# A change to a kernel

A Trainium2 kernel in Tile. Each change is traced through the code before it is run; then its result is given, and at the end why.

## The inputs

From the reference program:

~~~python
D_MODEL = 1024
BATCH = 1
SEQ = 256
DEPTH = 2
N_MIXERS = 2
N_RET_LAYERS = (DEPTH + N_MIXERS - 1) // N_MIXERS
N_SB_LAYERS = DEPTH // N_MIXERS
PLE_DIM = 256
D_FF = 2816
FFN_RES_WEIGHT = 0.5
RET_HEADS = 4
RET_DK = D_MODEL // RET_HEADS
RET_QK = RET_HEADS * RET_DK
RET_DV = 2 * RET_DK
RET_V = RET_HEADS * RET_DV
RET_IN = 2 * RET_QK + 2 * RET_V
RET_CHUNK = 128
ROPE_BASE = 10000.0
GN_EPS = 1e-5
SB_HEADS = 8
SB_DH = D_MODEL // SB_HEADS
SB_WIDTH = SB_HEADS * SB_DH
SB_IN = 3 * SB_WIDTH
SB_BLOCK = 128
N_NORMS = 8
RMS_EPS = 1e-6
CONV_WIDTH = D_MODEL
CONV_K = 3
N_HEADS = 16
HEAD_DIM = D_MODEL // N_HEADS
ATTN_WIDTH = N_HEADS * HEAD_DIM
MOBA_BLOCK = 256
MOBA_TOPK = 3
Q_CHUNK = 64
N_CONV_LAYERS = (DEPTH + 1) // 2
N_ATTN_LAYERS = DEPTH // 2
EPS = 1e-6
NEG = -1e30
_drawn_inputs = setup_inputs
def setup_inputs(seed=0):
    out = dict(first_inputs(seed))
    for name, value in second_inputs(seed + 1).items():
        if name != "x":
            out[name + "_2"] = value
    return out
def setup_inputs(seed=0):
    import zlib
    import numpy as np
    out = dict(_drawn_inputs(seed))
    spreads = {}
    factors = {'norm_g_2': 5.584, 'q_norm_g_2': 8.0, 'k_norm_g_2': 8.0}
    for name, (base, spread) in spreads.items():
        noise = np.random.default_rng([zlib.crc32(name.encode()), seed]).standard_normal(out[name].shape)
        drawn = base * np.exp(spread * noise) if base else spread * noise
        out[name] = __import__('jax').numpy.asarray(drawn.astype(out[name].dtype))
    for name, factor in factors.items():
        out[name] = (out[name] * factor).astype(out[name].dtype)
    return out
~~~

## The kernel

This version passes the check below. Parts that the changes do not touch are left out, as marked.

~~~python
from contextlib import ExitStack
import numpy as np
import concourse.bass as bass
import concourse.tile as tile
from concourse import mybir
from concourse._compat import with_exitstack
F32 = mybir.dt.float32
F32R = mybir.dt.float32r
BF16 = mybir.dt.bfloat16
AF = mybir.ActivationFunctionType
ALU = mybir.AluOpType
AX = mybir.AxisListType
PSUM = bass.MemoryType.PSUM
P = 128
S = 256
D = 1024
KB = D // P
FF = 2816
FC = 256
NCH = FF // FC
# ... lines 21 to 42 left out
class Weights:
# ... lines 44 to 46 left out
        self.raw = []
# ... lines 48 to 58 left out
            raw = self.raw_pool.tile([P, PIECE], F32, name=f"raw{j}", tag="raw", bufs=N_RAW)
# ... lines 60 to 65 left out
        raw = self.raw[j // 2][:, (j % 2) * HALF:(j % 2) * HALF + HALF]
        hi = self.hi_pool.tile([P, HALF], F32R, name=f"hi{j}", tag="hi", bufs=N_HALF)
# ... lines 68 to 96 left out
    def free(self, half):
        self.lag.append((self.clock, half.idx))
    def take(self, n):
        self.taken += 2 * n
        return self.half[self.taken - 2 * n:self.taken]
@with_exitstack
def tile_kernel(ctx, tc, A, stop=99):
# ... lines 104 to 107 left out
    wp_raw = ctx.enter_context(tc.tile_pool(name="wraw", bufs=N_RAW))
    wp_hi = ctx.enter_context(tc.tile_pool(name="whi", bufs=N_HALF))
    wp_lo = ctx.enter_context(tc.tile_pool(name="wlo", bufs=N_HALF))
    hp = ctx.enter_context(tc.tile_pool(name="hp", bufs=1))
    st = ctx.enter_context(tc.tile_pool(name="stat", bufs=6))
    acc = ctx.enter_context(tc.tile_pool(name="acc", bufs=4, space=PSUM))
    mmp = ctx.enter_context(tc.tile_pool(name="mm", bufs=2, space=PSUM))
    trp = ctx.enter_context(tc.tile_pool(name="tr", bufs=2, space=PSUM))
    def proj(w, c0):
        return [
            [(lambda r: r.rearrange("p (k n) -> p k n", k=4),
              w[kh * 512:(kh + 1) * 512, c0:c0 + 512].rearrange("(k p) n -> p k n", p=P))]
            for kh in range(2)
        ]
    def pair(wa, ca, wb, cb):
        return [
            [(lambda r, s=s: r.rearrange("p (k s n) -> p k s n", k=4, s=2)[:, :, s, :],
              w[kh * 512:(kh + 1) * 512, c:c + 256].rearrange("(k p) n -> p k n", p=P))
             for s, (w, c) in enumerate(((wa, ca), (wb, cb)))]
            for kh in range(2)
        ]
    def rows(w, r0):
        return [[(lambda r: r.rearrange("p (k n) -> p k n", k=2),
                  w[r0:r0 + 256, :].rearrange("(k p) n -> p k n", p=P))]]
    specs = []
    def ffn_specs(i, b):
        wg, wu, wd = A["ffn_w_gate"][i, b], A["ffn_w_up"][i, b], A["ffn_w_down"][i, b]
        gu = lambda c: pair(wg, c * FC, wu, c * FC)
        dn = lambda c: rows(wd, c * FC)
        out = gu(0)
        for c in range(1, NCH):
            out += gu(c) + dn(c - 1)
        return out + dn(NCH - 1)
    def ret_specs():
        w, wo = A["ret_w_in"][0], A["ret_w_out"][0]
# ... lines 143 to 152 stand in the diff
        for c in range(0, 1024, 256):
            out += pair(w, c, w, 1024 + c)
        out += proj(w, 2560)
        out += sum((rows(wo, 256 * r) for r in range(4)), [])
        return out
    def ple_specs(i):
        return rows(A["ple_w_proj"][i], 0) + proj(A["ple_w_gate"][i], 0) + proj(A["ple_w_gate"][i], 512)
    def conv_specs():
        w, wo = A["conv_w_in_2"][0], A["conv_w_out_2"][0]
        out = []
        for hf in range(2):
            for blk in (1, 2, 3, 0):
                out += proj(w, 1024 * blk + 512 * hf)
        return out + sum((rows(wo, 256 * r) for r in range(4)), [])
    def moba_specs():
        w, wo = A["attn_w_in_2"][0], A["attn_w_out_2"][0]
        out = proj(w, 3072) + proj(w, 3584) + proj(w, 2048)
        for c in range(0, 1024, 256):
            out += pair(w, c, w, 1024 + c)
        out += proj(w, 2560)
        return out + sum((rows(wo, 256 * r) for r in range(4)), [])
# ... lines 174 to 185 left out
    W = Weights(tc, wp_raw, wp_hi, wp_lo, specs)
# ... lines 187 to 253 left out
    def row_gain(i, n):
        gB = hp.tile([P, D], F32, name=f"gB{i}_{n}", tag="gB")
# ... lines 256 to 261 left out
    def mean_square(src, scale=1.0 / 32.0, name="ms"):
# ... lines 263 to 266 left out
    X = [None, None]
    R = [None, None]
    def prep(t, row):
        xh = hp.tile([P, KB, P], F32R, name=f"xh{t}", tag=f"xh{t}")
        xl = hp.tile([P, KB, P], F32R, name=f"xl{t}", tag=f"xl{t}")
        tr = [trp.tile([P, 4, P], F32, name="trx", tag="tr") for _ in range(2)]
        for kb in range(KB):
            nc.tensor.transpose(tr[kb % 2][:, kb // 2, :], h[t][:, kb * P:(kb + 1) * P], ident)
        split_gain([(xh[:, kb, :], xl[:, kb, :], tr[kb % 2][:, kb // 2, :], GT[:, kb, row:row + 1])
                    for kb in range(KB)])
        ms = mean_square(h[t])
        e = st.tile([P, 1], F32, name="mse", tag="mse")
        nc.gpsimd.tensor_scalar(e, ms, RMS_EPS, None, ALU.add)
        X[t] = (xh, xl)
        R[t] = power(e, name="rstd")
    def split_gain(blocks):
        for hi, lo, src, g in blocks:
            nc.scalar.activation(hi, src, AF.Copy, scale=g)
            nc.vector.scalar_tensor_tensor(lo, src, g, hi.bitcast(F32), ALU.mult, ALU.subtract)
    def mm3(ps, xh, xl, wh, wl, first, last):
        nc.tensor.matmul(ps, xh, wh, start=first, stop=False)
        nc.tensor.matmul(ps, xh, wl, start=False, stop=False)
        nc.tensor.matmul(ps, xl, wh, start=False, stop=last)
    def unit(t, hs, ps=None, kbs=range(KB), hooks=()):
        if ps is None:
            ps = mmp.tile([P, 512], F32, name="mm", tag="mm")
        xh, xl = X[t]
        for kb in kbs:
            p = hs[kb // 2]
            c = slice((kb % 2) * 512, (kb % 2) * 512 + 512)
            mm3(ps, xh[:, kb, :], xl[:, kb, :], p.hi[:, c], p.lo[:, c], kb == 0, kb == KB - 1)
            if t == 1 and kb % 2:
                W.free(p)
            W.tick(3)
            for at, f in hooks:
                if at == kb:
                    f()
        return ps
    def split_copy(dst_h, dst_l, src):
        nc.scalar.activation(dst_h, src, AF.Copy)
# ... lines 307 to 313 stand in the diff
                for k in range(2):
                    yh, yl = lhs(k)
# ... lines 316 to 321 stand in the diff
            return
        for k in range(2):
            yh, yl = lhs(k)
            for hf in range(2):
                nc.tensor.matmul(ac[hf], yh, hs[k].hi[:, cols[hf]], start=first and k == 0, stop=False)
                nc.tensor.matmul(ac[hf], yh, hs[k].lo[:, cols[hf]], start=False, stop=False)
            W.tick(4)
            for hf in range(2):
                nc.tensor.matmul(ac[hf], yl, hs[k].hi[:, cols[hf]], start=False, stop=False)
            if free:
                W.free(hs[k])
            W.tick(2)
    def add_normed(t, src, gB, weight):
        ms, sg = [], []
        for hf in range(2):
            ms.append(mean_square(src[hf], scale=1.0 / (32.0 * weight), name=f"pms{hf}"))
            s = hp.tile([P, 512], F32, name="post", tag="post", bufs=2)
            nc.vector.tensor_tensor(s, src[hf], gB[:, hf * 512:hf * 512 + 512], ALU.mult)
            sg.append(s)
        e = st.tile([P, 1], F32, name="pmse", tag="pmse")
        nc.gpsimd.tensor_scalar(e, ms[0], ms[1], RMS_EPS / weight ** 2, ALU.add, ALU.add)
        r = power(e, name="prstd")
        for hf in range(2):
            c = slice(hf * 512, hf * 512 + 512)
            nc.vector.scalar_tensor_tensor(h[t][:, c], sg[hf], r, h[t][:, c], ALU.mult, ALU.add)
    def ffn(i, b, gB, nxt, emb=None):
        row = i * 8 + 4 * b
        with tc.tile_pool(name="ffn", bufs=2) as fp:
            gup, dnp, hid, hT, mms = {}, {}, {}, {}, {}
            accs = [new_acc(), new_acc()]
            if emb is not None:
                ple_load(emb, fp)
            def GU(c, t, kbs=range(KB), hooks=()):
                if c not in gup:
                    gup[c] = W.take(2)
                ps = mms[t] = unit(t, gup[c], None if kbs[0] == 0 else mms[t], kbs, hooks)
                if kbs[-1] != KB - 1:
                    return
                sg = fp.tile([P, FC], F32, name="sg", tag="sg")
                nc.scalar.activation(sg, ps[:, 0:FC], AF.Silu, scale=R[t])
                hd = fp.tile([P, FC], F32, name="hid", tag="hid", bufs=4)
                nc.vector.scalar_tensor_tensor(hd, ps[:, FC:2 * FC], R[t], sg, ALU.mult, ALU.mult)
                hid[c, t] = hd
                idle()
            def T(c, ts):
                n = len(ts)
                tr = trp.tile([P, 2 * n, P], F32, name="trh", tag="tr")
                for m, t in enumerate(ts):
                    for k in range(2):
                        nc.tensor.transpose(tr[:, 2 * m + k, :], hid[c, t][:, k * P:(k + 1) * P], ident)
                hh = fp.tile([P, 4, P], F32R, name="hh", tag="hh", bufs=2)
                hl = fp.tile([P, 4, P], F32R, name="hl", tag="hl", bufs=2)
# ... lines 374 to 385 stand in the diff
            for c in range(1, L):
                if c == 6 and emb is not None:
                    ple_prep()
                GU(c, 0)
# ... lines 390 to 409 stand in the diff
    def retention(gB, nxt):
        row = 2
        with tc.tile_pool(name="ret", bufs=1) as rp:
# ... lines 413 to 418 left out
            accs = [new_acc(), new_acc()]
            cr, sr = [None, None], [None, None]
            rot, qk = {}, {}
            V, G, Y, YT = {}, {}, {}, {}
            def rope_scale(t):
                cr[t] = rp.tile([P, P], F32, name=f"cr{t}")
                sr[t] = rp.tile([P, P], F32, name=f"sr{t}")
                nc.vector.tensor_scalar(cr[t], cosT[:, t, :], R[t], None, ALU.mult)
                nc.vector.tensor_scalar(sr[t], sinT[:, t, :], R[t], None, ALU.mult)
            def QK(hd, t, pieces, hooks=()):
                ps = unit(t, pieces, hooks=hooks)
                if hd == 0:
                    rope_scale(t)
                pv = ps.rearrange("p (s n) -> p s n", s=4)
                a = rp.tile([P, 2, 2, P], F32, name="ra", tag="ra", bufs=2)
                b = rp.tile([P, 2, 2, P], F32, name="rb", tag="rb")
                cb = cr[t].rearrange("p (o n) -> p o n", o=1).broadcast_to([P, 4, P])
                sb = sr[t].rearrange("p (o n) -> p o n", o=1).broadcast_to([P, 4, P])
                nc.vector.tensor_tensor(a.rearrange("p x s n -> p (x s) n"), pv, cb, ALU.mult)
                nc.vector.tensor_tensor(b.rearrange("p x s n -> p (x s) n"), pv, sb, ALU.mult)
                nc.vector.tensor_tensor(a[:, :, 0, :], a[:, :, 0, :], b[:, :, 1, :], ALU.subtract)
                nc.vector.tensor_tensor(a[:, :, 1, :], a[:, :, 1, :], b[:, :, 0, :], ALU.add)
                rot[t] = a
            def QKT(hd, t):
                if t == 0:
                    qk[hd] = (rp.tile([P, 4, S], F32R, name="qkh", tag="qkh"),
                              rp.tile([P, 4, S], F32R, name="qkl", tag="qkl"))
                tr = trp.tile([P, 4, P], F32, name="trq", tag="tr")
                for k in range(4):
                    nc.tensor.transpose(tr[:, k, :], rot[t][:, k // 2, k % 2, :], ident)
                c = slice(t * P, t * P + P)
                split_copy(qk[hd][0][:, :, c], qk[hd][1][:, :, c], tr)
            def VU(hd, t, pieces):
                ps = unit(t, pieces)
                vh = rp.tile([P, 512], F32R, name=f"vh{t}", tag=f"vh{t}")
                vl = rp.tile([P, 512], F32R, name=f"vl{t}", tag=f"vl{t}")
# ... lines 455 to 462 stand in the diff
            def SC(hd):
                ps = mmp.tile([P, 384], F32, name="sT", tag="mm")
                qh, ql = qk[hd]
                for j, (o, i) in enumerate(((slice(0, 256), slice(0, 256)), (slice(256, 384), slice(128, 256)))):
                    js = slice(j * P, j * P + P)
                    for kb in range(2):
                        mm3(ps[:, o], qh[:, 2 + kb, js], ql[:, 2 + kb, js], qh[:, kb, i], ql[:, kb, i],
                            kb == 0, kb == 1)
                a = rp.tile([P, 384], F32, name="pa", tag="pa")
                ph = rp.tile([P, 384], F32R, name="ph", tag="ph")
                pl = rp.tile([P, 384], F32R, name="pl", tag="pl")
                nc.vector.tensor_tensor(a, ps, decs[hd], ALU.mult)
                nc.scalar.activation(ph, a, AF.Copy)
                nc.vector.tensor_tensor(pl, a, ph.bitcast(F32), ALU.subtract)
                return ph, pl
            def OO(hd, t, pp):
                ps = mmp.tile([P, 512], F32, name="oR", tag="mm")
                ph, pl = pp
                terms = [(0, 0)] if t == 0 else [(128, 0), (256, 1)]
                for n, (c, j) in enumerate(terms):
                    mm3(ps, ph[:, c:c + P], pl[:, c:c + P], V[j][0], V[j][1], n == 0, n == len(terms) - 1)
                bs = st.tile([P, 6], F32, name="bs", tag="bs")
                mv = st.tile([P, 2], F32, name="mv", tag="mv")
                nc.vector.bn_stats(bs, ps)
                nc.vector.bn_aggr(mv, bs)
                e = st.tile([P, 1], F32, name="gne", tag="gne")
                nc.gpsimd.tensor_scalar(e, mv[:, 1:2], GN_EPS, None, ALU.add)
                r = power(e, name="gnr")
                y = rp.tile([P, 512], F32, name="y", tag="y", bufs=2)
                nc.vector.scalar_tensor_tensor(y, ps, mv[:, 0:1], G[t], ALU.subtract, ALU.mult)
                nc.scalar.activation(y, y, AF.Copy, scale=r)
                Y[t] = y
            def YTr(hd, t):
                tr = [trp.tile([P, 2, P], F32, name="try", tag="tr") for _ in range(2)]
                for k in range(4):
                    nc.tensor.transpose(tr[k % 2][:, k // 2, :], Y[t][:, k * P:(k + 1) * P], ident)
                yh = rp.tile([P, 4, P], F32R, name=f"yh{t}", tag=f"yh{t}")
                yl = rp.tile([P, 4, P], F32R, name=f"yl{t}", tag=f"yl{t}")
                gain = lambda kk: GT[:, kk % 8, 21 + kk // 8:22 + kk // 8]
# ... lines 502 to 545 stand in the diff
        with tc.tile_pool(name="ple", bufs=1) as pp:
            wpp = W.take(1)
            accs = [new_acc(), new_acc()]
            def E(t):
                hh, hl = pT[t]
                out_mm(accs[t], lambda k: (hh[:, k, :], hl[:, k, :]), wpp, True, True, t == 1)
            p0, p1 = W.take(2), W.take(2)
            gm = [pp.tile([P, D], F32, name=f"gm{t}") for t in range(2)]
            def G(t, hf, p, hooks=()):
                ps = unit(t, p, hooks=hooks)
                sg = pp.tile([P, 512], F32, name="sig", tag="sig", bufs=2)
                nc.scalar.activation(sg, ps, AF.Sigmoid, scale=R[t])
                nc.vector.tensor_tensor(gm[t][:, hf * 512:hf * 512 + 512], sg, accs[t][hf], ALU.mult)
            E(0)
            G(0, 0, p0, [(5, lambda: prep(1, row))])
            E(1)
# ... lines 562 to 569 stand in the diff
            pn = fp.tile([P, S], F32, name="pn", tag="pn")
            nc.gpsimd.dma_start(pn, A["p"][i, 0, t * P:(t + 1) * P, :])
            pns[t] = pn
# ... lines 573 to 582 left out
    def stick(gB, nxt):
        row = 10
        with tc.tile_pool(name="sb", bufs=1) as sp:
            msk = sp.tile([P, 384], F32, name="msk")
            nc.gpsimd.dma_start(msk, A["sbmask"])
            V = [None, None]
            qk, nat = {}, {}
            Y = [(sp.tile([P, 4, S], F32R, name="yh"), sp.tile([P, 4, S], F32R, name="yl"))]
            scale = 128.0 ** -0.5
            def VU(t, p, hooks=()):
                ps = unit(t, p, hooks=hooks)
                vh = sp.tile([P, 512], F32R, name=f"vh{t}", tag=f"vh{t}", bufs=1)
                vl = sp.tile([P, 512], F32R, name=f"vl{t}", tag=f"vl{t}", bufs=1)
                nc.scalar.activation(vh, ps, AF.Copy, scale=R[t])
                nc.vector.scalar_tensor_tensor(vl, ps, R[t], vh.bitcast(F32), ALU.mult, ALU.subtract)
                V[t] = (vh, vl)
            def QK(t, p, hooks=()):
                ps = unit(t, p, hooks=hooks)
                n = sp.tile([P, 512], F32, name="qkn", tag="qkn", bufs=2)
                nc.vector.tensor_scalar(n[:, 0:256], ps[:, 0:256], R[t], scale, ALU.mult, ALU.mult)
                nc.scalar.activation(n[:, 256:512], ps[:, 256:512], AF.Copy, scale=R[t])
                nat[t] = n
            def QKT(t):
                if t == 0:
                    qk[0] = (sp.tile([P, 4, S], F32R, name="qkh", tag="qkh"),
                             sp.tile([P, 4, S], F32R, name="qkl", tag="qkl"))
                tr = trp.tile([P, 4, P], F32, name="trq", tag="tr")
                for k in range(4):
                    nc.tensor.transpose(tr[:, k, :], nat[t][:, k * P:(k + 1) * P], ident)
                c = slice(t * P, t * P + P)
                split_copy(qk[0][0][:, :, c], qk[0][1][:, :, c], tr)
            def Z(k):
                qh, ql = qk[0]
                ps = acc.tile([P, 384], F32, name="zT", tag="acc")
                for j, (o, i) in enumerate(((slice(0, 256), slice(0, 256)), (slice(256, 384), slice(128, 256)))):
                    js = slice(j * P, j * P + P)
                    mm3(ps[:, o], qh[:, 2 + k, js], ql[:, 2 + k, js], qh[:, k, i], ql[:, k, i], True, True)
                zm = sp.tile([P, 384], F32, name="zm", tag="zm", bufs=2)
                nc.vector.tensor_tensor(zm, ps, msk, ALU.add)
                ab = sp.tile([P, 384], F32, name="ab", tag="ab", bufs=2)
                nc.scalar.activation(ab, zm, AF.Abs)
                nc.scalar.activation(ab, ab, AF.Exp, scale=-1.0)
                nc.scalar.activation(ab, ab, AF.Ln, bias=1.0)
                nc.vector.scalar_tensor_tensor(ab, zm, 0.0, ab, ALU.max, ALU.add)
                sh = sp.tile([P, 384], F32R, name="sh", tag="sh", bufs=4)
                sl = sp.tile([P, 384], F32R, name="sl", tag="sl", bufs=4)
                nc.scalar.activation(sh, ab, AF.Copy)
                nc.vector.tensor_tensor(sl, ab, sh.bitcast(F32), ALU.subtract)
# ... lines 631 to 637 stand in the diff
                nc.tensor.matmul(ps[:, 128:256], tri[:, 1, :], sl[:, 256:384], start=False, stop=True)
                a = zm
                nc.vector.tensor_tensor(a, zm, ps, ALU.subtract)
                nc.scalar.activation(a, a, AF.Exp)
                ah = sp.tile([P, 384], F32R, name="ah", tag="sh", bufs=4)
                al = sp.tile([P, 384], F32R, name="al", tag="sl", bufs=4)
                nc.scalar.activation(ah, a, AF.Copy)
                nc.vector.tensor_tensor(al, a, ah.bitcast(F32), ALU.subtract)
# ... lines 646 to 652 stand in the diff
                    nc.tensor.matmul(ps[:, o], vh[:, c], ah[:, i], start=j == 0, stop=False)
                    nc.tensor.matmul(ps[:, o], vh[:, c], al[:, i], start=False, stop=False)
                    nc.tensor.matmul(ps[:, o], vl[:, c], ah[:, i], start=False, stop=j == 1)
                split_copy(Y[hd // 4][0][:, hd % 4, :], Y[hd // 4][1][:, hd % 4, :], ps)
            live = {}
            def qkt(f=None):
                QKT(0)
# ... lines 660 to 667 stand in the diff
                for n, q in enumerate(live.pop(pair)):
                    OT(2 * pair + n, q)
            def do(*steps):
                return lambda: [f(*a) for f, *a in steps]
            p = W.take(2)
            VU(0, p, [(5, lambda: prep(1, row))])
            VU(1, p)
            p = W.take(2)
# ... lines 676 to 694 stand in the diff
            Y = [(cv.tile([P, 4, S], F32R, name="yh"), cv.tile([P, 4, S], F32R, name="yl"))]
            un, bn, cs, zs = {}, {}, {}, {}
            for hf in range(2):
                uT = cv.tile([P, 4, S + 2], F32, name="uT", tag="uT", bufs=2)
                nc.gpsimd.memset(uT[:, :, 0:2], 0.0)
                for n, blk in enumerate("cxzb"):
                    p = W.take(2)
                    for t in range(2):
                        first = hf == 0 and n == 0 and t == 0
                        ps = unit(t, p, hooks=[(5, lambda: prep(1, row))] if first else ())
                        if blk == "c":
                            cs[t] = cv.tile([P, 512], F32, name=f"cs{t}", tag=f"cs{t}")
                            nc.scalar.activation(cs[t], ps, AF.Copy, scale=R[t])
                        elif blk == "x":
                            un[t] = cv.tile([P, 512], F32, name=f"un{t}", tag=f"un{t}")
                            nc.vector.scalar_tensor_tensor(un[t], ps, R[t], cs[t], ALU.mult, ALU.mult)
                        elif blk == "z":
                            zs[t] = cv.tile([P, 512], F32, name=f"zs{t}", tag=f"zs{t}")
                            nc.scalar.activation(zs[t], ps, AF.Silu, scale=R[t])
# ... lines 714 to 717 left out
                        else:
                            bn[t] = cv.tile([P, 512], F32, name=f"bn{t}", tag=f"bn{t}")
                            nc.vector.scalar_tensor_tensor(bn[t], ps, R[t], zs[t], ALU.mult, ALU.mult)
                if hf:
                    Y.append(tuple(hp.tile([P, 4, S], F32R, name=f"y{n}", tag=f"x{n}1") for n in "hl"))
                cT = cv.tile([P, 4, S], F32, name="cT", tag="cT")
                for k in range(4):
                    kb = 4 * hf + k
                    nc.vector.tensor_scalar(cT[:, k, :], uT[:, k, 0:S], GT[:, kb, 18:19], None, ALU.mult)
                    for j in (1, 2):
                        nc.vector.scalar_tensor_tensor(
                            cT[:, k, :], uT[:, k, j:S + j], GT[:, kb, 18 + j:19 + j], cT[:, k, :],
                            ALU.mult, ALU.add)
                for t in range(2):
# ... lines 732 to 735 left out
                    c = slice(t * P, t * P + P)
                    nc.vector.tensor_tensor(yc, cT[:, :, c], tr, ALU.mult)
                    yh, yl = (y[:, :, c] for y in Y[hf])
                    nc.scalar.activation(yh, yc, AF.Copy)
# ... lines 740 to 761 stand in the diff
                for hf in range(2):
                    cc = slice(hf * 512, hf * 512 + 512)
                    nc.vector.tensor_tensor(h[t][:, cc], h[t][:, cc], accs[t][hf], ALU.add)
                    if nxt is None:
                        nc.sync.dma_start(out[0, t * P:(t + 1) * P, cc], h[t][:, cc])
    def moba():
        row = 17
        with tc.tile_pool(name="mb", bufs=1) as mp:
            nd = mp.tile([P, 384], F32, name="nd")
            nc.gpsimd.dma_start(nd, A["ndist"])
            Y = [(mp.tile([P, 4, S], F32R, name="yh"), mp.tile([P, 4, S], F32R, name="yl"))]
            sz = [mp.tile([P, D], F32, name=f"sz{t}") for t in range(2)]
            V = [None, None]
            qk, nat = {}, {}
            def ZU(t, hf, p, hooks=()):
                ps = unit(t, p, hooks=hooks)
                nc.scalar.activation(sz[t][:, hf * 512:hf * 512 + 512], ps, AF.Silu, scale=R[t])
            def VU(t, p, hooks=()):
                ps = unit(t, p, hooks=hooks)
                vh = mp.tile([P, 512], F32R, name=f"vh{t}", tag=f"vh{t}")
                vl = mp.tile([P, 512], F32R, name=f"vl{t}", tag=f"vl{t}")
                nc.scalar.activation(vh, ps, AF.Copy, scale=R[t])
                nc.vector.scalar_tensor_tensor(vl, ps, R[t], vh.bitcast(F32), ALU.mult, ALU.subtract)
                V[t] = (vh, vl)
            def QK(t, p, hooks=()):
                ps = unit(t, p, hooks=hooks)
                n = mp.tile([P, 8, 64], F32, name="qkn", tag="qkn", bufs=3)
                nc.scalar.activation(n, ps.rearrange("p (h d) -> p h d", h=8), AF.Copy, scale=R[t])
                sq = mp.tile([P, 8, 64], F32, name="sq", tag="qkn", bufs=3)
                nc.scalar.activation(sq, n, AF.Square, scale=0.125)
                m = st.tile([P, 8], F32, name="hms", tag="hms")
                nc.vector.tensor_reduce(m, sq, AX.X, ALU.add)
                nc.gpsimd.tensor_scalar(m, m, RMS_EPS, None, ALU.add)
                f = power(m, n=8, name="hr")
                nc.vector.tensor_tensor(
                    n, n, f.rearrange("p (h o) -> p h o", o=1).broadcast_to([P, 8, 64]), ALU.mult)
                nat[t] = n.rearrange("p h d -> p (h d)")
            def QKT(t):
                if t == 0:
                    qk[0] = (mp.tile([P, 4, S], F32R, name="qkh", tag="qkh"),
                             mp.tile([P, 4, S], F32R, name="qkl", tag="qkl"))
                tr = [trp.tile([P, 2, P], F32, name="trq", tag="tr") for _ in range(2)]
                for k in (0, 2, 1, 3):
                    nc.tensor.transpose(tr[k // 2][:, k % 2, :], nat[t][:, k * P:(k + 1) * P], ident)
                c = slice(t * P, t * P + P)
                split_gain([(qk[0][0][:, 2 * s:2 * s + 2, c], qk[0][1][:, 2 * s:2 * s + 2, c], tr[s], qkg[:, s:s + 1])
                            for s in range(2)])
            def SC(hd):
                k = hd % 4
                r = slice(64 * (k % 2), 64 * (k % 2) + 64)
                qh, ql = qk[0][0][r, k // 2, :], qk[0][1][r, k // 2, :]
                kh, kl = qk[0][0][r, 2 + k // 2, :], qk[0][1][r, 2 + k // 2, :]
                ps = acc.tile([P, 384], F32, name="sN", tag="acc")
                for i, (o, j) in enumerate(((slice(0, 128), slice(0, 128)), (slice(128, 384), slice(0, 256)))):
# ... lines 816 to 833 stand in the diff
                    nc.tensor.transpose(tr[:, k * P:(k + 1) * P], e[:, k * P:(k + 1) * P], ident)
                ph = mp.tile([P, 384], F32R, name="ph", tag="ph", bufs=4)
                pl = mp.tile([P, 384], F32R, name="pl", tag="pl", bufs=4)
                split_copy(ph, pl, tr)
                return ph, pl
            def PV(hd, pp, o):
                ph, pl = pp
                c = slice((hd % 8) * 64, (hd % 8) * 64 + 64)
                for t, terms in enumerate(([(0, 0)], [(128, 0), (256, 1)])):
                    for n, (b, j) in enumerate(terms):
# ... lines 844 to 846 left out
            rs, o = [], []
            es, pts = {}, {}
            def qkt():
                QKT(0)
                QKT(1)
            def sc(*hds):
                for hd in hds:
                    es[hd] = SC(hd)
            def pt(*hds):
                for hd in hds:
                    pts[hd] = PT(es.pop(hd))
            def pv(*hds):
# ... lines 859 to 864 stand in the diff
                        on, o[g][t].rearrange("p (h d) -> p h d", h=8),
                        rs[g][:, t, :].rearrange("p (h o) -> p h o", o=1).broadcast_to([P, 8, 64]), ALU.mult)
                    of = on.rearrange("p h d -> p (h d)")
                    nc.vector.tensor_tensor(of, of, sz[t][:, g * 512:g * 512 + 512], ALU.mult)
                    ys[t] = of
            def heads_T(g):
                for t in range(2):
# ... lines 872 to 874 left out
                    c = slice(t * P, t * P + P)
                    split_copy(Y[g][0][:, :, c], Y[g][1][:, :, c], tr)
            def new_o():
                o.append(new_acc())
                rs.append(mp.tile([P, 2, 8], F32, name="rs", tag="rs", bufs=2))
            ys = {}
            do = lambda *steps: lambda: [f(*a) for f, *a in steps]
            for hf in range(2):
                p = W.take(2)
                ZU(0, hf, p, [(5, lambda: prep(1, row))] if hf == 0 else ())
                ZU(1, hf, p)
            p = W.take(2)
            VU(0, p)
            VU(1, p)
            p = W.take(2)
            QK(0, p)
            QK(1, p)
# ... lines 892 to 907 stand in the diff
                0: do((pv, 8, 9, 10, 11), (pt, 12, 13)),
                1: do((pt, 14, 15), (pv, 12, 13), (pv, 14, 15), (heads_out, 1)),
                3: do((heads_T, 1)),
            }
            project_out(Y, None, None, hooks)
# ... lines 913 to 925 left out
    prep(0, 0)
    for n, f in enumerate(phases[:stop]):
# ... lines 928 to 933 left out
def shape_constants():
    f = np.float32
    j = np.arange(P)[:, None]
    i = np.arange(P)[None, :]
    decay = np.zeros((4, P, 384), f)
    for hd in range(4):
        lg = np.log1p(-(2.0 ** (-5.0 - hd)))
        for c, (jt, it) in enumerate(((0, 0), (0, 1), (1, 1))):
            d = (i + P * it) - (j + P * jt)
            decay[hd, :, c * P:(c + 1) * P] = np.where(d >= 0, np.exp(np.maximum(d, 0) * lg), 0.0) / 16.0
    sbmask = np.zeros((P, 384), f)
    for c in (0, 2):
        sbmask[:, c * P:(c + 1) * P] = np.where(j < i, 0.0, -1e30)
# ... lines 947 to 953 stand in the diff
        "ident": np.eye(P, dtype=f),
        "decay": decay,
        "sbmask": sbmask,
        "ndist": ndist,
        "tri": tri,
        "inv": np.ascontiguousarray(np.broadcast_to(inv[None, :], (P, P))),
# ... lines 960 to 966 left out
def build(arrays, stop=99):
    import concourse.bacc as _bacc
    nc = _bacc.Bacc("TRN2", target_bir_lowering=False, num_devices=1)
    A = {}
    for name, a in arrays.items():
        A[name[3:-5]] = nc.dram_tensor(name, a.shape, mybir.dt.from_np(a.dtype), kind="ExternalInput").ap()
    A["out"] = nc.dram_tensor("out_0_dram", (1, S, D), F32, kind="ExternalOutput").ap()
# ... lines 974 to 984 left out
~~~

## The check

Each version is built for the chip and then run in the instruction-level simulator with its race detector on. The run must end, and the outputs must be finite and agree with the reference within bounds. A version can fail by a data race, a semaphore race, a deadlock, NaN or inf, wrong values, a read of memory that it has not written, or a refusal by the build. The simulator fills memory that was never written with NaN and refuses most reads of bytes that still belong to an earlier tile. Tile gives a tile its slot at its first write; tiles of one tag take their slots in the order in which the code first writes them, while other ready work may be reordered; a deadlock over slots is found when the kernel is built.

## Change 1, to the kernel above

~~~diff
--- before.py
+++ after.py
@@ -143,10 +143,10 @@
         out = []
         for h in range(4):
             out += pair(w, 256 * h, w, 1024 + 256 * h)
-            if h:
+            if 0 < h < 3:
                 out += rows(wo, 512 * (h - 1)) + rows(wo, 512 * (h - 1) + 256)
-            out += proj(w, 2048 + 512 * h) + proj(w, 4096 + 512 * h)
-        return out + rows(wo, 1536) + rows(wo, 1792)
+            out += proj(w, 4096 + 512 * h) + proj(w, 2048 + 512 * h)
+        return out + sum((rows(wo, r) for r in range(1024, 2048, 256)), [])
     def sb_specs():
         w, wo = A["sb_w_in"][0], A["sb_w_out"][0]
         out = proj(w, 2048)
@@ -307,7 +307,7 @@
         nc.vector.tensor_tensor(dst_l, src, dst_h.bitcast(F32), ALU.subtract)
     def new_acc():
         return [acc.tile([P, 512], F32, name=f"acc{hf}", tag="acc") for hf in range(2)]
-    def out_mm(ac, lhs, hs, first, last, free):
+    def out_mm(ac, lhs, hs, first, last, free, mid=None):
         cols = [slice(0, 512), slice(512, 1024)]
         if last:
             for hf in range(2):
@@ -316,6 +316,8 @@
                     mm3(ac[hf], yh, yl, hs[k].hi[:, cols[hf]], hs[k].lo[:, cols[hf]],
                         first and k == 0, k == 1)
                     W.tick(3)
+                if hf == 0 and mid:
+                    mid()
             if free:
                 W.free(hs[0])
                 W.free(hs[1])
@@ -374,12 +376,12 @@
                 split_copy(hh[:, 0:2 * n, :], hl[:, 0:2 * n, :], tr)
                 for m, t in enumerate(ts):
                     hT[c, t] = (hh[:, 2 * m:2 * m + 2, :], hl[:, 2 * m:2 * m + 2, :])
-            def DN(c, t):
+            def DN(c, t, mid=None):
                 if c not in dnp:
                     dnp[c] = W.take(1)
                 hh, hl = hT[c, t]
                 out_mm(accs[t], lambda k: (hh[:, k, :], hl[:, k, :]), dnp[c],
-                       c == 0, c == NCH - 1, t == 1)
+                       c == 0, c == NCH - 1, t == 1, mid)
             L = NCH - 1
             GU(0, 0, hooks=[(5, lambda: prep(1, row))])
             GU(0, 1)
@@ -390,20 +392,20 @@
                 T(c - 1, (0, 1))
                 GU(c, 1)
                 DN(c - 1, 0)
-                DN(c - 1, 1)
+                if c < L - 1:
+                    DN(c - 1, 1)
             GU(L, 0)
             T(L - 1, (0, 1))
-            GU(L, 1, range(0, 2))
+            DN(L - 2, 1)
             DN(L - 1, 0)
             T(L, (0,))
-            GU(L, 1, range(2, 4))
+            GU(L, 1, range(0, 2))
             DN(L, 0)
             add_normed(0, accs[0], gB, 0.5)
-            GU(L, 1, range(4, 8))
+            GU(L, 1, range(2, 8))
             DN(L - 1, 1)
             T(L, (1,))
-            prep(0, nxt)
-            DN(L, 1)
+            DN(L, 1, lambda: prep(0, nxt))
             add_normed(1, accs[1], gB, 0.5)
     def finish_mixer(t, ac, gB):
         add_normed(t, ac, gB, 1.0)
@@ -455,8 +457,8 @@
                 nc.scalar.activation(vh, ps, AF.Copy, scale=R[t])
                 nc.vector.scalar_tensor_tensor(vl, ps, R[t], vh.bitcast(F32), ALU.mult, ALU.subtract)
                 V[t] = (vh, vl)
-            def GUn(hd, t, pieces):
-                ps = unit(t, pieces)
+            def GUn(hd, t, pieces, hooks=()):
+                ps = unit(t, pieces, hooks=hooks)
                 g = rp.tile([P, 512], F32, name=f"g{t}", tag=f"g{t}")
                 nc.scalar.activation(g, ps, AF.Silu, scale=R[t])
                 G[t] = g
@@ -502,44 +504,51 @@
                 split_gain([(yh[:, k, :], yl[:, k, :], tr[k % 2][:, k // 2, :], gain(4 * hd + k))
                             for k in range(4)])
                 YT[t] = (yh, yl)
-            def OUT(hd, t, hs):
+            def OUT(hd, t, hs, qs=(0, 1), mid=None):
                 yh, yl = YT[t]
-                for q in range(2):
+                for q in qs:
                     out_mm(accs[t], lambda k: (yh[:, 2 * q + k, :], yl[:, 2 * q + k, :]), hs[2 * q:2 * q + 2],
-                           hd == 0 and q == 0, hd == 3 and q == 1, t == 1)
+                           hd == 0 and q == 0, hd == 3 and q == 1, t == 1, mid)
+            def step(f, *a):
+                return lambda: f(*a)
+            def sc(hd):
+                pp[hd] = SC(hd)
+            pp = {}
             for hd in range(4):
                 if hd < 3:
                     load_decay(hd + 1)
                 p = W.take(2)
-                QK(hd, 0, p, [(5, lambda: prep(1, row))] if hd == 0 else ())
-                if hd:
-                    YTr(hd - 1, 0)
-                QK(hd, 1, p)
-                QKT(hd, 0)
-                if hd:
-                    po = W.take(2)
-                    OUT(hd - 1, 0, po)
-                    YTr(hd - 1, 1)
-                    QKT(hd, 1)
+                if hd == 0:
+                    QK(hd, 0, p, [(5, step(prep, 1, row))])
+                    QK(hd, 1, p)
+                else:
+                    QK(hd, 0, p, [(2, step(OO, hd - 1, 0, pp[hd - 1]))])
+                    QK(hd, 1, p, [(2, step(OO, hd - 1, 1, pp[hd - 1])), (6, step(YTr, hd - 1, 0))])
+                    if hd < 3:
+                        po = W.take(2)
+                        OUT(hd - 1, 0, po)
+                p = W.take(2)
+                GUn(hd, 0, p, [(1, step(QKT, hd, 0)), (5, step(QKT, hd, 1))] +
+                    ([(3, step(YTr, hd - 1, 1))] if hd else []))
+                if 0 < hd < 3:
                     OUT(hd - 1, 1, po)
+                GUn(hd, 1, p, [(3, step(sc, hd))])
                 p = W.take(2)
                 VU(hd, 0, p)
-                if not hd:
-                    QKT(hd, 1)
                 VU(hd, 1, p)
-                p = W.take(2)
-                GUn(hd, 0, p)
-                pp = SC(hd)
-                GUn(hd, 1, p)
-                OO(hd, 0, pp)
-                OO(hd, 1, pp)
             po = W.take(2)
+            OUT(2, 0, po, (0,))
+            OO(3, 0, pp[3])
+            OO(3, 1, pp[3])
+            OUT(2, 0, po, (1,))
+            OUT(2, 1, po, (0,))
             YTr(3, 0)
+            OUT(2, 1, po, (1,))
+            YTr(3, 1)
+            po = W.take(2)
             OUT(3, 0, po)
             finish_mixer(0, accs[0], gB)
-            YTr(3, 1)
-            OUT(3, 1, po)
-            prep(0, nxt)
+            OUT(3, 1, po, mid=step(prep, 0, nxt))
             finish_mixer(1, accs[1], gB)
     def ple(i, gB, nxt):
         row = i * 8 + 6
@@ -562,8 +571,7 @@
             G(0, 1, p1)
             add_normed(0, [gm[0][:, 0:512], gm[0][:, 512:1024]], gB, 1.0)
             G(1, 0, p0)
-            G(1, 1, p1)
-            prep(0, nxt)
+            G(1, 1, p1, [(5, lambda: prep(0, nxt))])
             add_normed(1, [gm[1][:, 0:512], gm[1][:, 512:1024]], gB, 1.0)
     def ple_load(i, fp):
         for t in range(2):
@@ -631,7 +639,7 @@
                 return zm, sh, sl
             def RC(zz):
                 zm, sh, sl = zz
-                ps = acc.tile([P, 384], F32, name="rT", tag="acc")
+                ps = bank([P, 384], "rT")
                 nc.tensor.matmul(ps, tri[:, 0, :], sh, start=True, stop=False)
                 nc.tensor.matmul(ps, tri[:, 0, :], sl, start=False, stop=False)
                 nc.tensor.matmul(ps[:, 128:256], tri[:, 1, :], sh[:, 256:384], start=False, stop=False)
@@ -646,7 +654,7 @@
                 return ah, al
             def OT(hd, aa):
                 ah, al = aa
-                ps = acc.tile([P, S], F32, name="oT", tag="acc")
+                ps = bank([P, S], "oT")
                 c = slice((hd % 4) * P, (hd % 4) * P + P)
                 for j, (o, i) in enumerate(((slice(0, 256), slice(0, 256)), (slice(128, 256), slice(256, 384)))):
                     vh, vl = V[j]
@@ -660,8 +668,14 @@
                 QKT(1)
             def z(pair):
                 if pair == 0:
-                    nc.scalar.preload_act_table_set("natural_log_exp_and_others")
+                    pre = nc.scalar.preload_act_table_set("natural_log_exp_and_others")
+                    tc.keep_in_program_order(pre)
+                    tc.issue_after(pre)
                 live[pair] = [Z(0), Z(1)]
+            def bank(shape, name):
+                if len(Y) > 1:
+                    return mmp.tile(shape, F32, name=name, tag="mm")
+                return acc.tile(shape, F32, name=name, tag="acc")
             def rc(pair):
                 live[pair] = [RC(q) for q in live[pair]]
             def ot(pair):
@@ -676,19 +690,19 @@
             QK(0, p)
             QK(1, p)
             p = W.take(2)
-            QK(0, p, [(3, qkt), (7, do((z, 0)))])
-            QK(1, p, [(7, do((rc, 0)))])
-            p = W.take(2)
-            QK(0, p, [(3, qkt), (7, do((ot, 0), (z, 1)))])
-            QK(1, p, [(7, do((rc, 1)))])
-            p = W.take(2)
-            QK(0, p, [(3, qkt), (7, do((ot, 1), (z, 2)))])
-            QK(1, p, [(7, do((rc, 2)))])
-            p = W.take(2)
-            VU(0, p, [(3, qkt), (7, do((z, 3)))])
-            VU(1, p, [(7, do((rc, 3)))])
+            QK(0, p, [(3, qkt), (6, do((z, 0)))])
+            QK(1, p)
+            p = W.take(2)
+            QK(0, p, [(1, do((rc, 0))), (3, qkt), (6, do((ot, 0), (z, 1)))])
+            QK(1, p)
+            p = W.take(2)
+            QK(0, p, [(1, do((rc, 1))), (3, qkt), (6, do((ot, 1), (z, 2)))])
+            QK(1, p)
+            p = W.take(2)
+            VU(0, p, [(1, do((rc, 2))), (3, qkt), (6, do((z, 3)))])
+            VU(1, p)
             Y.append(tuple(hp.tile([P, 4, S], F32R, name=f"y{n}", tag=f"x{n}1") for n in "hl"))
-            project_out(Y, nxt, gB, {0: do((ot, 2)), 1: do((ot, 3))})
+            project_out(Y, nxt, gB, {0: do((rc, 3)), 1: do((ot, 2)), 2: do((ot, 3))})
     def conv(nxt):
         row = 16
         with tc.tile_pool(name="cv", bufs=1) as cv:
@@ -740,22 +754,23 @@
                     nc.vector.tensor_tensor(yl, yc, yh.bitcast(F32), ALU.subtract)
             project_out(Y, nxt)
     def project_out(Y, nxt, gB=None, hooks={}):
-        accs = [new_acc(), new_acc()]
+        accs = {}
         n = 0
         hs = W.take(4)
         order = [(0, 0), (1, 0), (0, 1), (1, 1)]
         for t, q in order:
             c = slice(t * P, t * P + P)
+            if q == 0:
+                accs[t] = new_acc()
             for r in range(2):
                 out_mm(accs[t], lambda k: tuple(y[:, 2 * r + k, c] for y in Y[q]),
                        hs[4 * q + 2 * r:4 * q + 2 * r + 2],
-                       q == 0 and r == 0, q == 1 and r == 1, t == 1)
+                       q == 0 and r == 0, q == 1 and r == 1, t == 1,
+                       (lambda: prep(0, nxt)) if t == 1 and nxt is not None else None)
                 if n in hooks:
                     hooks[n]()
                 n += 1
             if q == 1:
-                if t == 1 and nxt is not None:
-                    prep(0, nxt)
                 if gB is not None:
                     add_normed(t, accs[t], gB, 1.0)
                     continue
@@ -816,18 +831,14 @@
                     c = slice(i * P, i * P + P)
                     mm3(ps[:, o], qh[:, c], ql[:, c], kh[:, j], kl[:, j], True, True)
                 s = mp.tile([P, 384], F32, name="s", tag="s", bufs=4)
-                nc.vector.scalar_tensor_tensor(s, nd, float(2.0 ** (-8.0 * (hd + 1) / 16)), ps, ALU.mult, ALU.add)
+                nc.vector.scalar_tensor_tensor(s, nd, float(2.0 ** (-8.0 * (hd + 1) / 16)), ps, ALU.mult, ALU.subtract)
                 m = st.tile([P, 2], F32, name="smx", tag="smx")
-                nc.vector.tensor_reduce(m[:, 0:1], s[:, 0:128], AX.X, ALU.max)
-                nc.vector.tensor_reduce(m[:, 1:2], s[:, 128:384], AX.X, ALU.max)
-                nm = st.tile([P, 2], F32, name="nmx", tag="nmx")
-                nc.gpsimd.tensor_scalar(nm, m, -1.0, None, ALU.mult)
-                e = s
-                sm = st.tile([P, 2], F32, name="ssm", tag="ssm")
-                nc.scalar.activation(e[:, 0:128], s[:, 0:128], AF.Exp, bias=nm[:, 0:1], accum_out=sm[:, 0:1])
-                nc.scalar.activation(e[:, 128:384], s[:, 128:384], AF.Exp, bias=nm[:, 1:2], accum_out=sm[:, 1:2])
-                nc.vector.reciprocal(rs[hd // 8][:, :, hd % 8], sm)
-                return e
+                nc.vector.tensor_reduce(m[:, 0:1], s[:, 0:128], AX.X, ALU.min)
+                nc.vector.tensor_reduce(m[:, 1:2], s[:, 128:384], AX.X, ALU.min)
+                for i, c in enumerate((slice(0, 128), slice(128, 384))):
+                    nc.scalar.activation(s[:, c], s[:, c], AF.Exp, bias=m[:, i:i + 1], scale=-1.0,
+                                         accum_out=rs[hd // 8][:, i, hd % 8:hd % 8 + 1])
+                return s
             def PT(e):
                 tr = trp.tile([P, 384], F32, name="trP", tag="tr")
                 for k in range(3):
@@ -859,6 +870,7 @@
                 for hd in hds:
                     PV(hd, pts.pop(hd), o[hd // 8])
             def heads_out(g):
+                nc.vector.reciprocal(rs[g], rs[g])
                 for t in range(2):
                     on = mp.tile([P, 8, 64], F32, name="on", tag="qkn", bufs=3)
                     nc.vector.tensor_tensor(
@@ -892,16 +904,16 @@
             new_o()
             p = W.take(2)
             QK(0, p, [(6, qkt)])
-            QK(1, p, [(1, do((sc, 0, 1))), (4, do((sc, 2, 3))), (6, do((pt, 0, 1)))])
-            p = W.take(2)
-            QK(0, p, [(1, do((pt, 2, 3), (pv, 0, 1))), (3, do((pv, 2, 3))), (6, qkt)])
-            QK(1, p, [(1, do((sc, 4, 5))), (4, do((sc, 6, 7))), (6, do((pt, 4, 5)))])
-            p = W.take(2)
-            QK(0, p, [(1, do((pt, 6, 7), (pv, 4, 5))), (3, do((pv, 6, 7))), (5, do((heads_out, 0))), (6, qkt)])
+            QK(1, p, [(1, do((sc, 0, 1))), (3, do((sc, 2, 3))), (7, do((pt, 0, 1)))])
+            p = W.take(2)
+            QK(0, p, [(1, do((pt, 2, 3))), (3, do((pv, 0, 1))), (5, do((pv, 2, 3))), (6, qkt)])
+            QK(1, p, [(1, do((sc, 4, 5))), (3, do((sc, 6, 7))), (7, do((pt, 4, 5)))])
+            p = W.take(2)
+            QK(0, p, [(1, do((pt, 6, 7))), (3, do((pv, 4, 5))), (5, do((pv, 6, 7), (heads_out, 0))), (6, qkt)])
             new_o()
-            QK(1, p, [(1, do((sc, 8, 9))), (3, do((heads_T, 0))), (4, do((sc, 10, 11))), (6, do((pt, 8, 9)))])
-            p = W.take(2)
-            VU(0, p, [(1, do((pt, 10, 11))), (6, qkt)])
+            QK(1, p, [(1, do((sc, 8, 9))), (3, do((sc, 10, 11))), (5, do((heads_T, 0))), (7, do((pt, 8, 9)))])
+            p = W.take(2)
+            VU(0, p, [(2, do((pt, 10, 11))), (6, qkt)])
             VU(1, p, [(1, do((sc, 12, 13))), (4, do((sc, 14, 15)))])
             Y.append(tuple(hp.tile([P, 4, S], F32R, name=f"y{n}", tag=f"x{n}1") for n in "hl"))
             hooks = {
@@ -947,7 +959,7 @@
     ndist = np.zeros((P, 384), f)
     for c, (qt, kt) in enumerate(((0, 0), (1, 0), (1, 1))):
         d = (j + P * qt) - (i + P * kt)
-        ndist[:, c * P:(c + 1) * P] = np.where(d >= 0, -d, -1e33)
+        ndist[:, c * P:(c + 1) * P] = np.where(d >= 0, d, 1e33)
     tri = np.stack([(j >= i), np.ones((P, P), bool)]).astype(f)
     inv = np.power(f(10000.0), -(np.arange(P, dtype=f) / f(P))).astype(f)
     return {
~~~

### Trace

1. The diff in order.
- `ret_specs`: each head's G piece goes before its V piece, and the out-rows of head 2 move to the end.
- `out_mm` gains `mid`, called between the two column halves of a last group.
- `ffn` tail: `DN(L-2,1)` is delayed, `GU(L,1)` is split 0-2 and 2-8, and `prep(0,nxt)` sits inside `DN(L,1)`.
- `retention`: OO, YTr, QKT and SC become hooks inside `unit` (tags mm, tr, y, ph, yh/yl, qkh).
- `ple`: prep becomes a hook at kb 5.
- `stick`: late RC/OT use tag mm, steps are shifted, and the table preload gets two ordering calls.
- `project_out`: accumulators are created lazily, and prep goes through `mid`.
- `moba`: scores are negated, exp sums go straight into `rs`, and hooks move.
- `ndist` changes sign.

2. Do takes match specs in retention? `proj` and `pair` give two pieces, and `take(2)` returns four halves. The order for h=1 is QK, rows(0), G, V. The code takes QK p, then `po` under `if hd < 3`, then p for GUn, then p for VU. For h=0 and h=3 no rows are listed and none are taken. The tail `range(1024, 2048, 256)` gives four rows, two for head 2 and two for head 3, read by the two final `W.take(2)`. They match.

3. Weight slots. `po` (4 halves) is held through `GUn(hd,0,p)` (4 more), 8 in all, the same as `W.take(4)` in `project_out`. In the ffn tail, `DN(L-2,1)` frees its two halves before `DN(L-1,0)` takes. At `DN(L,0)`, three halves of gup, two of dn(L-1) and two of dn(L) are live: seven. The prefetch inside `Weights` is left out.

4. Retention, hd=0: QK units, then GUn(0,0) with QKT at 1 and 5, then GUn(0,1) with `sc` at 3, then VU. SC reads `qk[0]`, both halves written. `pp[0]` is set before hd=1 builds its hook list, which evaluates `pp[hd - 1]`. At hd=1, OO(0,0) runs at kb 2 of QK(1,0) and reads V and G of head 0. The one-slot `g0` is rewritten in GUn(1,0), and `vh0` in VU(1,0), both later in the code, so Tile orders them behind those reads.

5. mm has two slots: QK ps takes one, OO's ps the other. QK(1,1)'s ps needs either one of them, released by the last read of OO's ps or by the `pv` products. SC inside GUn(hd,1) takes the slot that the Silu of GUn(hd,0) released. At most two are open and no holder waits on a third. `ph`/`pl` are single, and SC(hd) writes them after both OO(hd-1) calls.

6. Could YT be overwritten early in the tail? YTr(2,0) and YTr(2,1) run in hd=3. `YTr(3, 0)` follows `OUT(2, 0, po, (1,))`, and `YTr(3, 1)` follows `OUT(2, 1, po, (1,))`. Each overwrite follows the last read. `Y` has two slots, and OO(3,0) comes after both YTr(2,.) calls. A start flag is set only for `hd == 0 and q == 0`, a stop only for head 3, q=1. Only that last call runs `mid`.

7. `mid` runs prep(0,nxt), which transposes h[0] into tag tr and writes xh0/xl0. `add_normed(0,...)`, `finish_mixer(0,...)` or the t=0 residual add precedes it in every caller. No later unit there reads X[0]. The open accumulators lie in acc banks, and tr tiles in others. In `ple`, the unit has already bound X[1], and the Sigmoid reads R[1].

8. ffn tiles: `hh` has two slots. T(L-1) holds the second while T(L-2) waits for `DN(L - 2, 1)`. T(L,(0,)) comes after that DN, and T(L,(1,)) after `DN(L - 1, 1)`. `GU(L, 1, range(2, 8))` resumes `mms[1]` with kb 0 already started, and `kbs[-1]` is 7. Closed.

9. stick: does sh run out? rc(2) makes two ah tiles and z(3) two sh tiles, filling four slots. rc(3), at n=0, comes before ot(2). RC's matmuls finish reading z(3)'s sh before the ah copy, so that slot frees. Even if the ah copy had to wait for OT(4), that matmul needs only rc(2)'s ah and an mm slot that RC's subtraction releases. There is no cycle.

10. PSUM and Y in stick: once `Y.append` has run, `bank` picks mm, so project_out's four acc slots meet no competitor. ot(2) at n=1 and ot(3) at n=2 write the four planes of Y[1], which is first read at (0,1), after n=3. ot(1) runs before the second VU, so V still holds heads 0-3.

11. Preload: `tc.issue_after(pre)` is not used in a `with`, so any edge it would add may be missing. That leaves order to priority and does not by itself alter values. Whether `tc.keep_in_program_order` accepts `pre` cannot be settled from the printed code.

12. moba values: s = slope·d − qk is the negated score. `ALU.min` takes its minimum, and exp(−s+min) equals exp(score−max). A masked entry is at least about 1e33/256 ≈ 4e30, finite, and gives exp 0. The diagonal keeps every row nonempty. One PSUM input is read. The bias is a [P,1] operand and the accumulator output is [P,1] of `rs`; the earlier fresh `sm` accumulator shows that no seed is needed.

13. Is `rs` full at `reciprocal(rs[g], rs[g])`? heads_out(0) follows sc 0-7, and heads_out(1) follows sc 8-15, both i written each time: 16 columns. rs[1] exists before sc(8), since `new_o()` stands ahead of that QK.

14. qkn has three slots. heads_out(0) writes on0 while nat0 and nat1 live, and on1 waits for qkt at 6. After that the new n takes one, and sq waits for heads_T(0), now at 5 of QK(1) instead of 3. What stands between is sc 8-11, which needs acc, four s slots (pt 6,7 already traced) and qk; none depends on sq. heads_T needs on0, on1 and tr. So sq's wait ends.

15. moba acc at the end: accs[0] has two slots, and o[1] two from hook 0. heads_out(1) at hook 1 reads o[1], and accs[1] is first written afterwards, at n=2. ph holds pt 8-11, and pv 8-11 precedes pt 12. No cycle.

16. Weighing: no certain fault was found. The riskiest new access is the qkn rotation around the delayed heads_T(0), closed because `(3, do((sc, 10, 11)))` and heads_T need no qkn slot that is waited for. The remaining risk is the unseen weight prefetch and the preload ordering call. The forecast is that the version passes.

Verdict before the run: it passes the check (chance of passing: 77 in 100).

### Result

The version passed the check.

## Why change 1 passed

A near version deadlocked:

~~~text
DeadlockException: Deadlock detected!
Tile gB1_5_7809 (needed by I-7810, InstDMACopy from kernel.py::256) is waiting for a slot of tag 'gB' of pool 'hp' (bufs=1); all of that tag's slots are held by gB1_3_6710.
Tile oT_7631 (needed by I-7632, InstMatmult from kernel.py::661) is waiting for a slot of tag 'acc' of pool 'acc' (bufs=4); all of that tag's slots are held by acc0_7540, acc0_7542, acc1_7541, acc1_7543.
Tile hi308_7675 (needed by I-7677, InstActivation from kernel.py::70) is waiting for a slot of tag 'hi' of pool 'whi' (bufs=10); all of that tag's slots are held by hi298_7361, hi299_7371, hi300_7388, hi301_7423, hi302_7514, hi303_7524, hi304_7548, hi305_7558, hi306_7653, hi307_7663.
[cut]
~~~

From that version to this one:

~~~diff
--- before.py
+++ after.py
@@ -640,5 +640,5 @@
             def RC(zz):
                 zm, sh, sl = zz
-                ps = acc.tile([P, 384], F32, name="rT", tag="acc")
+                ps = bank([P, 384], "rT")
                 nc.tensor.matmul(ps, tri[:, 0, :], sh, start=True, stop=False)
                 nc.tensor.matmul(ps, tri[:, 0, :], sl, start=False, stop=False)
@@ -655,5 +655,5 @@
             def OT(hd, aa):
                 ah, al = aa
-                ps = acc.tile([P, S], F32, name="oT", tag="acc")
+                ps = bank([P, S], "oT")
                 c = slice((hd % 4) * P, (hd % 4) * P + P)
                 for j, (o, i) in enumerate(((slice(0, 256), slice(0, 256)), (slice(128, 256), slice(256, 384)))):
@@ -673,4 +673,8 @@
                     tc.issue_after(pre)
                 live[pair] = [Z(0), Z(1)]
+            def bank(shape, name):
+                if len(Y) > 1:
+                    return mmp.tile(shape, F32, name=name, tag="mm")
+                return acc.tile(shape, F32, name=name, tag="acc")
             def rc(pair):
                 live[pair] = [RC(q) for q in live[pair]]
@@ -751,5 +755,5 @@
             project_out(Y, nxt)
     def project_out(Y, nxt, gB=None, hooks={}):
-        accs = [new_acc(), new_acc()]
+        accs = {}
         n = 0
         hs = W.take(4)
@@ -757,4 +761,6 @@
         for t, q in order:
             c = slice(t * P, t * P + P)
+            if q == 0:
+                accs[t] = new_acc()
             for r in range(2):
                 out_mm(accs[t], lambda k: tuple(y[:, 2 * r + k, c] for y in Y[q]),
~~~

The fragile place is the `stick` tail. Change 1 moves `ot(3)` to hook 2, and `project_out` calls `hooks[n]()` after the `out_mm` of that trip. Trip n=2 is (1, 0) with r=0, so `accs[1]` has already been written. With `accs[0]`, all four `acc` slots then belong to accumulators. They cannot be released before the q=1 products, which read planes of `Y[1]` that `ot(3)` has yet to write.

In the near version `OT` also drew from tag `acc`. Its message shows the loop: `oT_7631` waits while `acc0_7540, acc0_7542, acc1_7541, acc1_7543` hold every slot. The waits of `gB1_5_7809` and `hi308_7675` are likely consequences: the norms and weight frees behind those products never come.

The passing version draws `oT` through `bank`. `Y.append` has run by then, so `if len(Y) > 1:` selects tag `mm`, which has two slots. No unit of `stick` is still to come, and `split_copy` releases each bank. The old kernel kept `oT` in `acc` safely because `ot(3)` stood at hook 1, before `accs[1]` was first written.

The rule comes from the check's text (a slot is given at first write, in code order) and the near version's message. Tile stopped at build, so that version gives no program for a chip.

The trace in hindsight. The forecast was right. Step 10 decided it: "`bank` picks mm, so project_out's four acc slots meet no competitor". It did not spell out the cycle that would otherwise close, with `ot(3)` after `accs[1]`'s first write. Step 16 ranked the qkn rotation of step 14 as the riskiest place; the near run points to `oT` instead.

Step 3 left the prefetch in `Weights` unseen, and step 11 left open whether `tc.keep_in_program_order` accepts `pre`. The pass settles both for this build and simulator: the weights found slots and the call was accepted. It also confirms that steps 9, 14 and 15 end without a cycle. The effect of the bare `tc.issue_after(pre)` on order is not shown by any run.

To carry over. When a hook that takes a PSUM tile moves past the first write of long-lived accumulators, count the slots of its tag at the new place, and check whether the accumulators' last products need that hook's output.
